# A change to a kernel

A Trainium2 kernel in raw Bass. Each change is traced through the code before it is run; then its result is given, and at the end why.

## The inputs

From the reference program:

~~~python
D_MODEL = 1024
BATCH = 1
SEQ = 1024
DEPTH = 2
A_HEADS = 8
A_HEAD_DIM = 64
A_WIDTH = A_HEADS * A_HEAD_DIM
IDX_HEADS = 8
IDX_DIM = 64
TOPK_MAX = 256
Q_BLOCK = 128
REL_BUCKETS = 32
REL_MAX_DIST = 128
B_HEADS = 4
B_KEY_DIM = 64
B_VAL_DIM = 128
B_KEY_WIDTH = B_HEADS * B_KEY_DIM
B_VAL_WIDTH = B_HEADS * B_VAL_DIM
GATE_RANK = 16
GATE_NORMALIZER = 16.0
GLA_CHUNK = 64
LRU_WIDTH = D_MODEL
LRU_BLOCKS = 4
LRU_BLOCK_DIM = LRU_WIDTH // LRU_BLOCKS
CONV_WIDTH = 4
LRU_C = 8.0
EPS = 1e-6
N_EVEN = (DEPTH + 1) // 2
N_ODD = DEPTH // 2
EVEN_SPLIT_SIZES = (
    A_WIDTH, A_WIDTH, A_WIDTH, A_WIDTH,
    IDX_HEADS * IDX_DIM, IDX_DIM, IDX_HEADS,
    B_KEY_WIDTH, B_KEY_WIDTH, B_VAL_WIDTH,
    B_VAL_WIDTH, GATE_RANK,
)
EVEN_IN = sum(EVEN_SPLIT_SIZES)
MIX_WIDTH_EVEN = A_WIDTH + B_VAL_WIDTH
kernel_name = "hybrid_dsa_gla_rglru_sandwich"
_drawn_inputs = setup_inputs
def setup_inputs(seed: int = 0) -> dict:
    key = jax.random.key(seed)
    ks = jax.random.split(key, 20)
    f32 = jnp.float32
    def nrm(k, shape, scale):
        return jax.random.normal(k, shape, f32) * scale
    u = jax.random.uniform(ks[16], (N_ODD, LRU_WIDTH), f32, 0.9, 0.999)
    a0 = u ** (1.0 / LRU_C)
    return {
        'x': nrm(ks[0], (BATCH, SEQ, D_MODEL), 1.0),
        'rel_bias': nrm(ks[1], (REL_BUCKETS, A_HEADS), 0.2),
        'pre_norm': 1.0 + nrm(ks[2], (DEPTH, D_MODEL), 0.05),
        'post_norm': 1.0 + nrm(ks[3], (DEPTH, D_MODEL), 0.05),
        'even_w_in': nrm(ks[4], (N_EVEN, D_MODEL, EVEN_IN), D_MODEL ** -0.5),
        'even_gate_w2': nrm(ks[5], (N_EVEN, GATE_RANK, B_KEY_WIDTH), GATE_RANK ** -0.5),
        'even_gate_b2': nrm(ks[6], (N_EVEN, B_KEY_WIDTH), 0.1),
        'even_w_out': nrm(ks[7], (N_EVEN, MIX_WIDTH_EVEN, D_MODEL), MIX_WIDTH_EVEN ** -0.5),
        'odd_w_in': nrm(ks[8], (N_ODD, D_MODEL, 2 * LRU_WIDTH), D_MODEL ** -0.5),
        'odd_conv_w': nrm(ks[9], (N_ODD, CONV_WIDTH, LRU_WIDTH), CONV_WIDTH ** -0.5),
        'odd_conv_b': nrm(ks[10], (N_ODD, LRU_WIDTH), 0.02),
        'odd_w_a': nrm(ks[11], (N_ODD, LRU_BLOCKS, LRU_BLOCK_DIM, LRU_BLOCK_DIM), LRU_BLOCK_DIM ** -0.5),
        'odd_b_a': nrm(ks[12], (N_ODD, LRU_WIDTH), 0.02),
        'odd_w_x': nrm(ks[13], (N_ODD, LRU_BLOCKS, LRU_BLOCK_DIM, LRU_BLOCK_DIM), LRU_BLOCK_DIM ** -0.5),
        'odd_b_x': nrm(ks[14], (N_ODD, LRU_WIDTH), 0.02),
        'odd_lambda': jnp.log(a0) - jnp.log1p(-a0),
        'odd_w_out': nrm(ks[15], (N_ODD, LRU_WIDTH, D_MODEL), LRU_WIDTH ** -0.5),
    }
def setup_inputs(seed=0):
    import zlib
    import numpy as np
    out = dict(_drawn_inputs(seed))
    spreads = {}
    factors = {'rel_bias': 3.087, 'odd_b_a': 22.387, 'odd_b_x': 8.0}
    for name, (base, spread) in spreads.items():
        noise = np.random.default_rng([zlib.crc32(name.encode()), seed]).standard_normal(out[name].shape)
        drawn = base * np.exp(spread * noise) if base else spread * noise
        out[name] = __import__('jax').numpy.asarray(drawn.astype(out[name].dtype))
    for name, factor in factors.items():
        out[name] = (out[name] * factor).astype(out[name].dtype)
    return out
~~~

## The kernel

This version passes the check below. Parts that the changes do not touch are left out, as marked.

~~~python
from contextlib import ExitStack, contextmanager
import numpy as np
import concourse.bass as bass
from concourse import mybir
F32 = mybir.dt.float32
F32R = mybir.dt.float32r
BF16 = mybir.dt.bfloat16
I32 = mybir.dt.int32
ALU = mybir.AluOpType
ACT = mybir.ActivationFunctionType
P = 128
T = 1024
D = 1024
NT = T // P
KD = D // P
HALF = 512
A_HEADS, A_DIM = 8, 64
PAIRS = A_HEADS // 2
TOPK = 256
B_HEADS, B_KEY, B_VAL = 4, 64, 128
CHUNK = 64
NCH = T // CHUNK
RANK = 16
BUCKETS, MAX_DIST = 32, 128
NEAR = 2 * P
LRU_BLOCKS = 4
EPS = 1e-6
LRU_C = 8.0
NEG = -3.0e38
AQ, AK, AV, AG = 0, 512, 1024, 1536
IQ, IK, BQ, BV, BG, BLR = 2048, 2560, 2632, 3144, 3656, 4168
IW_BLR_AT = 96
QBS = list(range(TOPK // P, NT))
GROUPS = ([2, 5, 7], [3, 4, 6])
COL = {qb: n for n, qb in enumerate(GROUPS[0] + GROUPS[1])}
BITS = 31
LOGIT_SCALE = (A_DIM ** -0.5, 1.0)
def pieces(w):
    return (1, w) if w <= HALF else (2, w // 2)
class Tally:
    def __init__(self, sem):
        self.sem, self.n = sem, 0
    def __call__(self, ins, by=1):
        ins.then_inc(self.sem, by)
        self.n = self.n + by
        return ins
@contextmanager
def rounds(eng, count, *per_round):
    bases = [t.n for t, _ in per_round]
    with eng.Fori(0, count) as i:
        for (t, step), base in zip(per_round, bases):
            t.n = base + i * step
        yield i
    for (t, step), base in zip(per_round, bases):
        t.n = base + count * step
def build(nc, x, rel_bias, pre_norm, post_norm, even_w_in, even_gate_w2, gate_b2, even_w_out,
          odd_w_in, odd_channels, odd_w_a, odd_w_x, odd_w_out, near_buckets, out):
    ctx = ExitStack()
    KB = 1024
    BASE = 16512
    R0, R1, R2, R3 = BASE, BASE + 64 * KB, BASE + 128 * KB, BASE + 168 * KB
    R4 = R3 + 39424
    def at(name, shape, dt, offset):
        return nc.alloc_sbuf_tensor_at(name, shape, dt, offset=offset)
    def dram(name, shape):
        return nc.dram_tensor(name, shape, F32).ap()
    def sem(name):
        return ctx.enter_context(nc.semaphore(name))
# ... lines 69 to 73 left out
    xc = at("xc", [P, 2, T], F32, R0 + 32 * KB)
    xcH = at("xcH", [P, 2, T], F32R, R0 + 40 * KB)
# ... lines 76 to 108 left out
    def score_of(qb):
        return score[:, sc_off[qb]:sc_off[qb] + (qb + 1) * P]
    def mask_of(qb):
        return mask[:, mk_off[qb]:mk_off[qb] + (qb + 1) * P]
# ... lines 113 to 117 left out
    SM = R1 + 40 * KB + 256
# ... lines 119 to 167 left out
    t_r = at("t_r", [P, T], F32, R3 + 12 * KB)
    t_i = at("t_i", [P, T], F32, R3 + 16 * KB)
    t_a = at("t_a", [P, T], F32, R3 + 20 * KB)
    t_t = at("t_t", [P, T], F32, R3 + 24 * KB)
    silu_g = at("silu_g", [P, 2, T], F32, R0 + 56 * KB)
    xr = at("xr", [P, T + 4], F32, R3 + 28 * KB)
# ... lines 174 to 189 left out
    conv_w = small[:, 68:100].rearrange("p (c j) -> p c j", j=4)
    conv_b, bias_a, bias_x = small[:, 100:108], small[:, 108:116], small[:, 116:124]
    lam, lam_e, lam_p, lam_n = (small[:, 124 + 8 * n:132 + 8 * n] for n in range(4))
    lam_z = small[:, 164:172]
    ps = ctx.enter_context(nc.psum_tensor("ps", [P, 8, HALF], F32))
# ... lines 195 to 200 left out
    def row(a):
        return bass.AP(tensor=a.tensor, offset=a.offset, ap=[[0, P], [1, D]])
    C_BQK, C_BV, C_AG, C_BG, C_AV, C_PAIR, C_WOE, C_ODD, C_WOO = 4, 8, 12, 16, 20, 24, 32, 40, 56
    def dst_slot(c):
        return c % 2 if C_PAIR <= c < C_WOE else c % 4
    Q_IQ, Q_MIX, Q_IW, Q_BQK, Q_BV, Q_AG, Q_BG, Q_GATE, Q_AV, Q_PAIR = 0, 8, 10, 11, 19, 35, 43, 51, 55, 71
    def used_up(c):
        if c < C_BQK:
            return 2 * c + 2
        if c < C_BV:
            return Q_BQK + 2 * (c - C_BQK) + 2
        if c < C_AG:
            return Q_BV + NT * ((c - C_BV) // 2 + 1)
        if c < C_AV:
            return Q_AG + 2 * (c - C_AG) + 2
        return Q_AV + NT * ((c - C_AV) // 2 + 1)
    small_in = sem("small_in")
    x_in = [sem("x_in0"), sem("x_in1")]
    raw_in = [sem("raw_in0"), sem("raw_in1")]
# ... lines 220 to 246 left out
    xr_ready, conv_done, xch_done, xcl_done = sem("xr_ready"), sem("conv_done"), sem("xch_done"), sem("xcl_done")
    odd_full, xr_pad, sgg_done, silu_g_done = sem("odd_full"), sem("xr_pad"), sem("sgg_done"), sem("silu_g_done")
    gate_full, gate_sig, decay_done, tanh_done, ratio_done, mult_done, y_done = (
        sem(n) for n in ("gate_full", "gate_sig", "decay_done", "tanh_done", "ratio_done", "mult_done", "y_done"))
    x2_in, o2_out = [sem("x2_in0"), sem("x2_in1")], [sem("o2_out0"), sem("o2_out1")]
    ys_hi, ys_lo, mix2_full, post2_rms, post2_done, x2_ready = (sem(n) for n in ("ys_hi", "ys_lo", "mix2_full", "post2_rms", "post2_done", "x2_ready"))
    dve_step, act_step, pool_step, pe_step = sem("dve_step"), sem("act_step"), sem("pool_step"), sem("pe_step")
    S_BANK = [2, 4]
    def keys(qb):
        return max(NEAR, (qb + 1) * P)
    UNITS = [(e, qb) for e in range(2) for qb in range(NT)]
# ... lines 258 to 263 left out
    NU, NG = len(UNITS), len(TURNS)
    block = ctx.enter_context(nc.Block())
    @block.sync
    def _(sp):
        def load_raw(c):
            if c >= 2:
                sp.wait_ge(w_lo, c - 1)
            starts = {0: IQ, C_BQK: BQ, C_BV: BV, C_AG: AG, C_BG: BG, C_AV: AV}
            if c < C_PAIR:
                at_col = starts[c // 4 * 4] + c % 4 * P
                src = w_even[:, :, at_col:at_col + P]
            elif c < C_WOE:
                at_col = (AQ, AK)[c % 2] + (c - C_PAIR) // 2 * P
                src = w_even[:, :, at_col:at_col + P]
            elif c < C_ODD or c >= C_WOO:
                k = c - (C_WOE if c < C_ODD else C_WOO)
                w = even_w_out if c < C_ODD else odd_w_out
                sp.dma_start(raw_row[:, c % 2, :], w[0, k * P:(k + 1) * P, :]).then_inc(raw_in[c % 2], 16)
                return
            else:
                n, j = divmod(c - C_ODD, 4)
                at_col = j // 2 * D + (2 * n + j % 2) * P
                src = w_odd[:, :, at_col:at_col + P]
            sp.dma_start(raw[:, c % 2, :, :], src).then_inc(raw_in[c % 2], 16)
        def load_x(t):
            if t >= 2:
                sp.wait_ge(h_ready, t - 1)
            sp.dma_start(xt0[:, t % 2, :], x[0, t * P:(t + 1) * P, :]).then_inc(x_in[t % 2], 16)
# ... lines 292 to 317 left out
        for c in range(C_AG, C_AV):
            for hf in range(2):
                sp.wait_ge(proj_free, Q_AG + 2 * (c - C_AG) + hf + 1)
                sp.dma_start(gate_d[c - C_AG, :, hf * HALF:(hf + 1) * HALF], gst[:, hf, :]).then_inc(gate_out[hf], 16)
            if c + 3 < C_AV + 2:
                load_raw(c + 3)
# ... lines 324 to 331 left out
        for p in range(PAIRS):
# ... lines 333 to 340 left out
            for e in range(2):
# ... lines 342 to 344 left out
                for dst, half in ((qS[0:64, e, :], stH[src, 0, :]), (qS[64:P, e, :], stL[src, 0, :]),
                                  (kSH[0:64, e, :], stH[src, 1, :]), (kSH[64:P, e, :], stH[src, 1, :]),
                                  (kSL[0:64, e, :], stL[src, 1, :]), (kSL[64:P, e, :], stL[src, 1, :])):
                    sp.dma_start(dst.bitcast(F32), half.bitcast(F32)).then_inc(stacked[e], 16)
                if p:
                    sp.wait_ge(near_ready, NU * (p - 1) + NT * (e + 1))
# ... lines 351 to 373 left out
            if t >= 1 and t - 1 < NT:
                u = t - 1
                sp.wait_ge(x1_ready, u + 1)
                sp.dma_start(x1_d[u * P:(u + 1) * P, :], xt1[:, u % 2, :]).then_inc(x1_out[u % 2], 16)
        for e in range(2):
            sp.wait_ge(x1_out[e], 16 * NT // 2)
        sp.wait_ge(h1_ready, NT)
        def load_gates(n):
            for g, w in enumerate((odd_w_a, odd_w_x)):
                sp.dma_start(gw_raw[:, g, :, :], w[0, n].rearrange("(k p) e -> p k e", p=P)).then_inc(gw_in, 16)
        load_gates(0)
        for n in range(LRU_BLOCKS):
            for j in range(4):
                c = C_ODD + 4 * n + j + 2
                load_raw(c)
            if n + 1 < LRU_BLOCKS:
                sp.wait_ge(gw_lo, n + 1)
                load_gates(n + 1)
        sp.wait_ge(y_done, KD + 2)
        sp.dma_start(wpost[:, :], row(post_norm[1])).then_inc(row_in, 16)
        for t in range(2):
            sp.dma_start(xt2[:, t % 2, :], x1_d[t * P:(t + 1) * P, :]).then_inc(x2_in[t % 2], 16)
        for k in range(2, KD):
            load_raw(C_WOO + k)
        for t in range(NT):
            sp.wait_ge(x2_ready, t + 1)
            sp.dma_start(out[0, t * P:(t + 1) * P, :], tmp2[:, t % 2, :]).then_inc(o2_out[t % 2], 16)
            if t + 2 < NT:
                sp.dma_start(xt2[:, t % 2, :], x1_d[(t + 2) * P:(t + 3) * P, :]).then_inc(x2_in[t % 2], 16)
        for e in range(2):
            sp.wait_ge(o2_out[e], 16 * NT // 2)
    @block.gpsimd
    def _(pool):
        def low(c):
            pool.wait_ge(w_hi, c + 1)
            if C_WOE <= c < C_ODD or c >= C_WOO:
                k = c - (C_WOE if c < C_ODD else C_WOO)
                hi, lo = (woH, woL) if c < C_ODD else (w2oH, w2oL)
                pool.tensor_tensor(lo[:, k, :], raw_row[:, c % 2, :], hi[:, k, :].bitcast(F32), ALU.subtract).then_inc(w_lo, 1)
            else:
                s = dst_slot(c)
                pool.tensor_tensor(wL[:, s, :, :], raw[:, c % 2, :, :], wH[:, s, :, :].bitcast(F32), ALU.subtract).then_inc(w_lo, 1)
# ... lines 416 to 475 left out
        def low_pair(c, s):
            pool.wait_ge(w_hi, c + 1)
            pool.tensor_tensor(wL[:, s, :, :], raw[:, s, :, :], wH[:, s, :, :].bitcast(F32), ALU.subtract).then_inc(w_lo, 1)
        def near_bias(p, u):
            e, qb = UNITS[u]
            w = min(NEAR, (qb + 1) * P)
            if u % NT == 0:
                pool.wait_ge(near_in[e], 16 * p + 16)
            pool.wait_ge(s_masked, NU * p + u + 1)
            dst = mask_of(qb)[:, (qb + 1) * P - w:]
            pool.tensor_tensor(dst, nearm[:, qb, NEAR - w:NEAR], near[:, e, NEAR - w:NEAR], ALU.add).then_inc(near_ready, 1)
        with rounds(pool, PAIRS - 1) as p:
            for u in range(NU):
# ... lines 489 to 508 left out
        def low_odd(c, s):
            pool.wait_ge(w_hi, c + 1)
            pool.tensor_tensor(wL[:, s, :, :], raw[:, s % 2, :, :], wH[:, s, :, :].bitcast(F32), ALU.subtract).then_inc(w_lo, 1)
        def low_gates(n):
            pool.wait_ge(gw_hi, n + 1)
            pool.tensor_tensor(gwL[:, :, :, :], gw_raw[:, :, :, :], gwH[:, :, :, :].bitcast(F32), ALU.subtract).then_inc(gw_lo, 1)
        def odd_weights(n, last):
            low_odd(C_ODD + 4 * n + 2, 2)
            low_odd(C_ODD + 4 * n + 3, 3)
            low_gates(n)
            if not last:
                low_odd(C_ODD + 4 * n + 4, 0)
                low_odd(C_ODD + 4 * n + 5, 1)
# ... lines 522 to 533 left out
    def _(act):
        def high(c):
            act.wait_ge(raw_in[c % 2], 16 * (c // 2 + 1))
            if C_WOE <= c < C_ODD or c >= C_WOO:
                k = c - (C_WOE if c < C_ODD else C_WOO)
                if c < C_ODD:
                    act.wait_ge(proj_full, Q_PAIR + 4 * PAIRS)
                else:
                    act.wait_ge(odd_full, 5 + 8 * LRU_BLOCKS)
                act.activation((woH if c < C_ODD else w2oH)[:, k, :], raw_row[:, c % 2, :], ACT.Copy).then_inc(w_hi, 1)
                return
            if 4 <= c < C_PAIR + 2:
                act.wait_ge(proj_full, used_up(c - 4))
            act.activation(wH[:, dst_slot(c), :, :], raw[:, c % 2, :, :], ACT.Copy).then_inc(w_hi, 1)
        steps = Tally(act_step)
        def own(ins):
            steps(ins)
            act.wait_ge(act_step, steps.n)
        def square(t, tile, ss, junk):
            own(act.activation(junk[:, :], tile, ACT.Square, accum_out=ss[:, t:t + 1]))
        def root(t, ss, done):
            act.activation(rms[:, t:t + 1], ss[:, t:t + 1], ACT.Sqrt, bias=epst, scale=1.0 / D).then_inc(done, 1)
# ... lines 556 to 559 left out
        def norm0(t):
            act.wait_ge(x_in[t % 2], 16 * (t // 2 + 1))
            square(t, xt0[:, t % 2, :], ssq, junk0)
            root(t, ssq, rms_ready)
# ... lines 564 to 593 left out
        for hf in range(2):
# ... lines 595 to 650 left out
        for t in range(NT + 1):
            if t < NT:
                act.wait_ge(kn_full, t + 1)
                if t >= 2:
                    act.wait_ge(u_full, 2 * (t - 1))
                act.activation(kn[:, t % 2, :, :], ps[:, t % 2, 0:2 * P].rearrange("p (a n) -> p a n", a=2), ACT.Copy).then_inc(kn_ready, 1)
            if t:
                u = t - 1
# ... lines 659 to 663 left out
                for h in range(B_HEADS):
                    ins = act.activation(gjunk[:, h, :], ps[:, b, h * B_VAL:(h + 1) * B_VAL], ACT.Square,
                                         accum_out=gssq[:, u * B_HEADS + h:u * B_HEADS + h + 1])
                ins.then_inc(o_out, 1)
        act.wait_ge(o_out, NT)
        act.activation(grms, gssq, ACT.Sqrt, bias=epst, scale=1.0 / B_VAL).then_inc(o_out, 1)
        for s in range(2):
            high(C_AV + 2 * s + 2)
            high(C_AV + 2 * s + 3)
            for t in range(NT):
                q = Q_AV + NT * s + t
                act.wait_ge(proj_full, q + 1)
                act.activation(v[:, t, s * NEAR:(s + 1) * NEAR], ps[:, q % 2, 0:NEAR], ACT.Copy).then_inc(proj_free, 1)
        act.wait_ge(par_in, 16)
        own(act.activation(lam_e, lam, ACT.Abs))
        act.activation(lam_e, lam_e, ACT.Exp, scale=-1.0).then_inc(lam_1, 1)
        act.sem_inc(turn_out, 2)
        act.sem_inc(gate_sig, 1)
        def split_pair(f):
            j, hf = divmod(f, 2)
            act.activation(stH[:, j, hf * HALF:(hf + 1) * HALF], ps[:, 0, :], ACT.Copy, scale=LOGIT_SCALE[j]).then_inc(proj_high, 1)
        for f in range(4):
            act.wait_ge(proj_full, Q_PAIR + f + 1)
            split_pair(f)
        def high_pair(c, s, p):
            act.wait_ge(raw_in[s], 16 * (C_PAIR // 2 + p + 2))
            act.wait_ge(proj_full, Q_PAIR + 2 * (c - C_PAIR - 1))
            act.activation(wH[:, s, :, :], raw[:, s, :, :], ACT.Copy).then_inc(w_hi, 1)
        def attention(p, last):
            for u in range(NU + 1):
# ... lines 694 to 712 left out
                if u:
                    for g in per_unit[u - 1]:
                        first, m = TURNS[g]
                        act.wait_ge(turn_full, 3 + NG * p + g + 1)
                        act.wait_ge(pv_done, NG * p + g + 1)
                        act.activation(pT[:, g % 2, 0:m * P], ps[:, (1, 6)[g % 2], 0:m * P], ACT.Copy).then_inc(turn_out, 1)
        with rounds(act, PAIRS - 1) as p:
            attention(p, False)
        attention(PAIRS - 1, True)
        for k in range(KD):
            act.wait_ge(gt_in[k % 2], 16 * (k // 2 + 1))
            if k >= 2:
                act.wait_ge(mix_done, k - 1)
            act.activation(sg[:, k % 2, :], gt[:, k % 2, :], ACT.Sigmoid).then_inc(sig_done, 1)
        high(C_ODD)
        high(C_ODD + 1)
        act.wait_ge(mix_done, KD)
        def split_mix(t):
            if t >= 2:
                act.wait_ge(mix_full, t - 1)
            act.activation(msH[:, t % 2, :, :], mixT[:, :, t * P:(t + 1) * P], ACT.Copy).then_inc(ms_hi, 1)
        split_mix(0)
        split_mix(1)
        for t in range(NT + 1):
            if t < NT:
                b = S_BANK[t % 2]
                act.wait_ge(mix_full, t + 1)
                own(act.activation(junk2[:, :].rearrange("p (b w) -> p b w", b=2), ps[:, b:b + 2, :], ACT.Square, accum_out=ssq[:, t:t + 1]))
                root(t, ssq, post_rms)
                if t + 2 < NT:
                    split_mix(t + 2)
                act.wait_ge(x1_ready, t + 1)
                square(t, xt1[:, t % 2, :], ssq, junk2)
                root(t, ssq, rms1_ready)
            if t:
                u = t - 1
                act.wait_ge(h1_turned, u + 1)
                act.activation(h1H[:, :, u * P:(u + 1) * P], ps[:, 6:8, :].rearrange("p b (k n) -> p (b k) n", n=P),
                               ACT.Copy).then_inc(h1h_done, 1)
        act.wait_ge(xr_pad, 1)
        def high_odd(c, s, n):
            act.wait_ge(odd_full, 3 + 2 * (c - C_ODD - 2))
            act.activation(wH[:, s, :, :], raw[:, s % 2, :, :], ACT.Copy).then_inc(w_hi, 1)
        def odd_block(n, last):
            act.wait_ge(raw_in[0], 16 * (2 * n + C_ODD // 2 + 2))
            high_odd(C_ODD + 4 * n + 2, 2, n)
            act.wait_ge(raw_in[1], 16 * (2 * n + C_ODD // 2 + 2))
            high_odd(C_ODD + 4 * n + 3, 3, n)
            act.wait_ge(gw_in, 32 * n + 32)
            act.wait_ge(gate_full, 1 + 4 * n)
            act.activation(gwH[:, :, :, :], gw_raw[:, :, :, :], ACT.Copy).then_inc(gw_hi, 1)
            for j in range(2):
                for hf in range(2):
                    act.wait_ge(odd_full, 5 + 8 * n + 2 * j + hf + 1)
                    act.wait_ge(conv_done, 1 + 2 * n + j)
                    act.activation(xr[:, 3 + hf * HALF:3 + (hf + 1) * HALF], ps[:, hf, :], ACT.Copy).then_inc(xr_ready, 1)
                act.wait_ge(conv_done, 1 + 2 * n + j + 1)
                act.activation(xcH[:, j, :], xc[:, j, :], ACT.Copy).then_inc(xch_done, 1)
            if not last:
                act.wait_ge(raw_in[0], 16 * (2 * n + C_ODD // 2 + 3))
                high_odd(C_ODD + 4 * n + 4, 0, n)
            for j in range(2):
                act.wait_ge(y_done, 2 * n + j + 1)
                for hf in range(2):
                    act.wait_ge(odd_full, 5 + 8 * n + 4 + 2 * j + hf + 1)
                    act.activation(silu_g[:, j, hf * HALF:(hf + 1) * HALF], ps[:, hf, :], ACT.Sigmoid).then_inc(sgg_done, 1)
                if not last and j == 0:
                    act.wait_ge(raw_in[1], 16 * (2 * n + C_ODD // 2 + 3))
                    high_odd(C_ODD + 4 * n + 5, 1, n)
            for j in range(2):
                J = 2 * n + j
                act.wait_ge(y_done, J + 2)
                for g, dst, bias in ((0, t_r, bias_a), (1, t_i, bias_x)):
                    act.wait_ge(gate_full, 1 + 4 * n + 2 * j + g + 1)
                    b = S_BANK[g]
                    act.activation(dst[:, :].rearrange("p (b w) -> p b w", b=2), ps[:, b:b + 2, :], ACT.Sigmoid,
                                   bias=bias[:, bass.ds(J, 1)]).then_inc(gate_sig, 1)
                act.wait_ge(gate_sig, 1 + 4 * n + 2 * j + 1)
                act.activation(t_a[:, :], t_r[:, :], ACT.Exp, scale=lam_n[:, bass.ds(J, 1)]).then_inc(decay_done, 1)
                act.activation(t_t[:, :], t_r[:, :], ACT.Tanh, scale=lam_p[:, bass.ds(J, 1)]).then_inc(tanh_done, 1)
                act.wait_ge(ratio_done, J + 1)
                act.activation(t_r[:, :], t_t[:, :], ACT.Sqrt).then_inc(mult_done, 1)
        act.wait_ge(lam_3, 1)
        with rounds(act, LRU_BLOCKS - 1) as n:
            odd_block(n, False)
        odd_block(LRU_BLOCKS - 1, True)
        for k in range(KD):
            high(C_WOO + k)
        act.wait_ge(y_done, KD + 2)
        def split_y(t):
            if t >= 2:
                act.wait_ge(mix2_full, t - 1)
            act.activation(ysH[:, t % 2, :, :], y[:, :, t * P:(t + 1) * P], ACT.Copy).then_inc(ys_hi, 1)
        split_y(0)
        split_y(1)
        for t in range(NT):
            b = S_BANK[t % 2]
            act.wait_ge(mix2_full, t + 1)
            own(act.activation(junk3[:, :].rearrange("p (b w) -> p b w", b=2), ps[:, b:b + 2, :], ACT.Square, accum_out=ssq[:, t:t + 1]))
            root(t, ssq, post2_rms)
            if t + 2 < NT:
                split_y(t + 2)
    @block.vector
    def _(dve):
        steps = Tally(dve_step)
        def own(ins):
            steps(ins)
            dve.wait_ge(dve_step, steps.n)
        dve.sem_inc(s_masked, NT)
        dve.sem_inc(out_done, 1)
# ... lines 823 to 846 left out
        for hf in range(2):
# ... lines 848 to 855 left out
        for qb in QBS:
            w = (qb + 1) * P
            for h in range(A_HEADS):
                dve.wait_ge(relu_done, n + 1)
                if h == 0:
                    dve.tensor_scalar(score_of(qb), relu[:, n % 2, 0:w], wq[:, qb, h:h + 1], None, ALU.mult).then_inc(acc_done, 1)
                else:
                    dve.wait_ge(acc_done, n)
                    dve.scalar_tensor_tensor(score_of(qb), relu[:, n % 2, 0:w], wq[:, qb, h:h + 1], score_of(qb),
                                             ALU.mult, ALU.add).then_inc(acc_done, 1)
                n += 1
        dve.wait_ge(diag_done, len(QBS))
# ... lines 868 to 871 left out
        own(dve.tensor_copy(bit_i[:, 0:BITS - 1], bitf[:, 1:BITS]))
        def count(qb, threshold, op, dst):
            j = COL[qb]
            return steps(dve.tensor_scalar(junk1[:, j % 3, 0:(qb + 1) * P], score_of(qb), threshold, None, op, ALU.add,
                                           accum_out=dst[:, j:j + 1]))
        for g in range(2):
            for qb in GROUPS[g]:
                count(qb, 0.0, ALU.is_ge, cnt)
            dve.wait_ge(dve_step, steps.n)
        own(dve.tensor_scalar(rej[:, :], cnt[:, :], float(TOPK), -1.0, ALU.is_lt, ALU.mult))
        own(dve.tensor_scalar(cand[:, :], rej[:, :], 1 << 30, None, ALU.bitwise_xor))
        def settle(g, i, more):
            cols = slice(3 * g, 3 * g + 3)
            own(dve.tensor_scalar(rej[:, cols], cnt[:, cols], float(TOPK), bitf[:, i], ALU.is_lt, ALU.mult))
            if more:
                own(dve.scalar_tensor_tensor(cand[:, cols], cand[:, cols], bit_i[:, i], rej[:, cols],
                                             ALU.bitwise_xor, ALU.bitwise_xor))
            else:
                own(dve.tensor_tensor(cand[:, cols], cand[:, cols], rej[:, cols], ALU.bitwise_xor))
        for g in range(2):
            for qb in GROUPS[g]:
                count(qb, cand_f[:, COL[qb]:COL[qb] + 1], ALU.is_ge, cnt)
            dve.wait_ge(dve_step, steps.n)
        with rounds(dve, BITS - 1, (steps, 10)) as i:
            for g in range(2):
# ... lines 897 to 901 left out
        for g in range(2):
            for qb in GROUPS[g]:
                count(qb, cand_f[:, COL[qb]:COL[qb] + 1], ALU.is_gt, cnt)
            dve.wait_ge(dve_step, steps.n)
        own(dve.tensor_scalar(need[:, :], cnt[:, :], -1.0, float(TOPK), ALU.mult, ALU.add))
        for qb in QBS:
# ... lines 908 to 915 left out
        for hf in range(2):
# ... lines 917 to 932 left out
        for t in range(NT):
# ... lines 934 to 939 left out
            for c in (2 * t, 2 * t + 1):
# ... lines 941 to 947 left out
                for pr in range(2):
                    for e in range(2):
                        rows = slice(64 * e, 64 * e + 64)
                        ins = dve.scalar_tensor_tensor(state[rows, (c + 1) % 4, pr, :], state[rows, c % 4, pr, :],
                                                       decay[rows, pr, c:c + 1],
                                                       ps[rows, 6 + c % 2, pr * 2 * B_VAL + e * B_VAL:pr * 2 * B_VAL + (e + 1) * B_VAL],
                                                       ALU.mult, ALU.add)
                ins.then_inc(st_ready, 1)
        dve.wait_ge(o_out, NT + 1)
        dve.reciprocal(grstd, grms).then_inc(gla_norm, 1)
        dve.wait_ge(lam_1, 1)
        own(dve.tensor_scalar(lam_p, lam_e, 2.0, None, ALU.add))
# ... lines 960 to 969 left out
        own(dve.tensor_scalar(lam_n, lam_p, -LRU_C, None, ALU.mult))
        dve.tensor_scalar(lam_p, lam_p, LRU_C, None, ALU.mult).then_inc(lam_3, 1)
        def low_pair_result(f):
            j, hf = divmod(f, 2)
            cols = slice(hf * HALF, (hf + 1) * HALF)
            dve.scalar_tensor_tensor(stL[:, j, cols], ps[:, 0, :], LOGIT_SCALE[j], stH[:, j, cols].bitcast(F32),
                                     ALU.mult, ALU.subtract).then_inc(proj_free, 1)
# ... lines 977 to 980 left out
        def attention(p, last):
            for u in range(NU + 2):
                s = u % 2
                if u < NU:
# ... lines 985 to 998 left out
                    dve.wait_ge(s_masked, NT + NU * p + u + 1)
                    dve.tensor_scalar(nmx[:, s:s + 1], mx[:, s:s + 1], -1.0, None, ALU.mult).then_inc(max_ready, 1)
                if not last and u >= 5 and u % 4 == 1 and u // 4 - 1 < 4:
                    f = u // 4 - 1
# ... lines 1003 to 1008 left out
                if u >= 2:
# ... lines 1010 to 1012 left out
                    cols = a_nat[:, qb, :].rearrange("p (a e n) -> p a e n", e=2, n=A_DIM)[:, bass.ds(p, 1), e, :]
                    dve.tensor_scalar(cols, ps[:, 7:8, e * A_DIM:(e + 1) * A_DIM], rl[:, r:r + 1], None, ALU.mult).then_inc(out_done, 1)
        with rounds(dve, PAIRS - 1, (steps, NU)) as p:
            attention(p, False)
# ... lines 1017 to 1023 left out
        dve.wait_ge(row_in, 32)
        def after(t, full_rms, xt, tmp, x_in_sems, posts, xs, wait_out=None):
            b = S_BANK[t % 2]
            dve.wait_ge(full_rms, t + 1)
            own(dve.reciprocal(rstd[:, t:t + 1], rms[:, t:t + 1]))
            if wait_out is not None:
                wait_out()
            dve.scalar_tensor_tensor(tmp[:, t % 2, :].rearrange("p (b w) -> p b w", b=2), ps[:, b:b + 2, :], rstd[:, t:t + 1],
                                     wpost[:, :].rearrange("p (b w) -> p b w", b=2), ALU.mult, ALU.mult).then_inc(posts, 1)
            dve.wait_ge(posts, t + 1)
            dve.wait_ge(x_in_sems[t % 2], 16 * (t // 2 + 1))
            dst = xt if wait_out is None else tmp
            dve.tensor_tensor(dst[:, t % 2, :], xt[:, t % 2, :], tmp[:, t % 2, :], ALU.add).then_inc(xs, 1)
        for t in range(NT + 1):
            if t < NT:
                after(t, post_rms, xt1, tmp1, x1_in, post_done, x1_ready)
                dve.wait_ge(rms1_ready, t + 1)
                own(dve.reciprocal(rstd[:, t:t + 1], rms[:, t:t + 1]))
                if t >= 2:
                    dve.wait_ge(h1_turned, t - 1)
                dve.scalar_tensor_tensor(hn1[:, t % 2, :], xt1[:, t % 2, :], rstd[:, t:t + 1], wpre1[:, :],
                                         ALU.mult, ALU.mult).then_inc(h1_ready, 1)
            if t:
                u = t - 1
                dve.wait_ge(h1h_done, u + 1)
                toks = slice(u * P, (u + 1) * P)
                dve.tensor_tensor(h1L[:, :, toks], ps[:, 6:8, :].rearrange("p b (k n) -> p (b k) n", n=P),
                                  h1H[:, :, toks].bitcast(F32), ALU.subtract).then_inc(h1l_done, 1)
        dve.memset(xr[:, 0:3], 0.0).then_inc(xr_pad, 1)
        dve.wait_ge(mix_full, NT)
        with rounds(dve, LRU_BLOCKS, (steps, 2 * 3 + 2 * 5)) as n:
            for j in range(2):
                J = bass.ds(2 * n + j, 1)
                dve.wait_ge(xr_ready, 4 * n + 2 * j + 2)
                own(dve.tensor_scalar(xc[:, j, :], xr[:, 0:T], conv_w[:, J, 0], conv_b[:, J], ALU.mult, ALU.add))
                for i in range(1, 4):
                    ins = dve.scalar_tensor_tensor(xc[:, j, :], xr[:, i:i + T], conv_w[:, J, i], xc[:, j, :], ALU.mult, ALU.add)
                    if i < 3:
                        own(ins)
                    else:
                        ins.then_inc(conv_done, 1)
            for j in range(2):
                dve.wait_ge(xch_done, 2 * n + j + 1)
                dve.wait_ge(gate_full, 1 + 4 * n)
                dve.tensor_tensor(xcL[:, j, :], xc[:, j, :], xcH[:, j, :].bitcast(F32), ALU.subtract).then_inc(xcl_done, 1)
            for j in range(2):
                for hf in range(2):
                    cols = slice(hf * HALF, (hf + 1) * HALF)
                    dve.wait_ge(sgg_done, 4 * n + 2 * j + hf + 1)
                    dve.tensor_tensor(silu_g[:, j, cols], ps[:, hf, :], silu_g[:, j, cols], ALU.mult).then_inc(silu_g_done, 1)
            for j in range(2):
                dve.wait_ge(tanh_done, 2 * n + j + 1)
                own(dve.tensor_scalar(t_r[:, :], t_t[:, :], 1.0, None, ALU.add))
                own(dve.reciprocal(t_r[:, :], t_r[:, :]))
                dve.scalar_tensor_tensor(t_t[:, :], t_t[:, :], 2.0, t_r[:, :], ALU.mult, ALU.mult).then_inc(ratio_done, 1)
                dve.wait_ge(gate_sig, 1 + 4 * n + 2 * j + 2)
                own(dve.tensor_tensor(t_i[:, :], t_i[:, :], xc[:, j, :], ALU.mult))
                dve.wait_ge(mult_done, 2 * n + j + 1)
                own(dve.tensor_tensor(t_i[:, :], t_i[:, :], t_r[:, :], ALU.mult))
                dve.wait_ge(decay_done, 2 * n + j + 1)
                yt = y[:, bass.ds(2 * n + j, 1), :].rearrange("p a n -> p (a n)")
                own(dve.tensor_tensor_scan(yt, t_a[:, :], t_i[:, :], 0.0, ALU.mult, ALU.add))
                dve.tensor_tensor(yt, yt, silu_g[:, j, :], ALU.mult).then_inc(y_done, 1)
        dve.wait_ge(row_in, 48)
        for t in range(NT):
            def stored():
                if t >= 2:
                    dve.wait_ge(o2_out[t % 2], 16 * (t // 2))
            after(t, post2_rms, xt2, tmp2, x2_in, post2_done, x2_ready, stored)
    @block.tensor
    def _(pe):
        steps = Tally(pe_step)
        def own(ins):
            steps(ins)
            pe.wait_ge(pe_step, steps.n)
        def three(dst, lhs, rhs, k, nk):
            (lH, lL), (rH, rL) = lhs, rhs
            pe.matmul(dst, lH, rH, start=k == 0, stop=False)
            pe.matmul(dst, lH, rL, start=False, stop=False)
            return pe.matmul(dst, lL, rH, start=False, stop=k == nk - 1)
        def weights_first(bank, weights, hf, xs=(hH, hL), ks=range(KD)):
            cols = slice(hf * HALF, (hf + 1) * HALF)
            for k in ks:
                last = three(ps[:, bank, :], [w[:, k, :] for w in weights], [h[:, k, cols] for h in xs], k, KD)
            return last
        def column_chunk(c, s, q, parity):
            pe.wait_ge(w_lo, c + 1)
            for hf in range(2):
                pe.wait_ge(proj_free, q + hf - 1)
                weights_first((parity + hf) % 2, (wH[:, s], wL[:, s]), hf).then_inc(proj_full, 1)
# ... lines 1114 to 1116 left out
        pe.wait_ge(w2_in, 48)
        pe.matmul(ps[0:A_HEADS, 7, 0:3 * P], reltab[:, :], nbt[:, :], start=True, stop=True).then_inc(bias_sum, 1)
        pe.wait_ge(const_done, 3)
        def turn_h(t, src, first_bank, full):
            for k in range(KD):
                last = pe.transpose(ps[:, first_bank + k // 4, k % 4 * P:(k % 4 + 1) * P], src[:, t % 2, k * P:(k + 1) * P], ident[:, :])
            last.then_inc(full, 1)
# ... lines 1124 to 1137 left out
        for hf in range(2):
# ... lines 1139 to 1148 left out
        def stacked_product(b, w, q, kh, kl):
            banks, wb = pieces(w)
            for i in range(banks):
                pe.matmul(ps[:, b + i, 0:wb], q, kh[:, i * wb:(i + 1) * wb], start=True, stop=False)
                last = pe.matmul(ps[:, b + i, 0:wb], q, kl[:, i * wb:(i + 1) * wb], start=False, stop=True)
            return last
        n = 0
        for qb in QBS:
            for h in range(A_HEADS):
                if n >= 2:
                    pe.wait_ge(relu_done, n - 1)
                stacked_product(S_BANK[n % 2], (qb + 1) * P, iqS[:, h, qb * P:(qb + 1) * P], ikH, ikL).then_inc(sc_full, 1)
                n += 1
        for c in range(C_BQK, C_BV):
            column_chunk(c, c % 4, Q_BQK + 2 * (c - C_BQK), Q_BQK % 2)
        def tokens_first(s, q0, parity, c0):
            pe.wait_ge(w_lo, c0 + 2)
            for t in range(NT):
                pe.wait_ge(proj_free, q0 + t - 1)
                toks = slice(t * P, (t + 1) * P)
                for k in range(KD):
                    last = three(ps[:, (parity + t) % 2, 0:NEAR], (hH[:, k, toks], hL[:, k, toks]),
                                 (wH[:, 2 * s:2 * s + 2, k, :], wL[:, 2 * s:2 * s + 2, k, :]), k, KD)
                last.then_inc(proj_full, 1)
# ... lines 1173 to 1179 left out
        for pr in range(2):
            for hf in range(2):
                q = Q_GATE + 2 * pr + hf
                pe.wait_ge(proj_free, q - 1)
                pe.matmul(ps[:, q % 2, :], w2[rank_rows, pr, :], iwblr[rank_rows, hf * HALF:(hf + 1) * HALF],
                          start=True, stop=True).then_inc(proj_full, 1)
        pe.wait_ge(proj_free, Q_AV)
        pe.wait_ge(decs_ready, 2)
# ... lines 1188 to 1235 left out
        def pair_part(f, part, c):
            j, hf = divmod(f, 2)
            return weights_first(0, (wH[:, j], wL[:, j]), hf, ks=range(2 * part, 2 * part + 2))
# ... lines 1239 to 1299 left out
        def out_tile(t, s, mh, ml, woh, wol, lo_done, freed, full):
            pe.wait_ge(lo_done, t + 1)
            if freed is not None:
                pe.wait_ge(freed, t - 1)
            for hf in range(2):
                cols = slice(hf * HALF, (hf + 1) * HALF)
                for k in range(KD):
                    last = three(ps[:, S_BANK[s] + hf, :], (mh[:, s, k, :], ml[:, s, k, :]), (woh[:, k, cols], wol[:, k, cols]), k, KD)
            last.then_inc(full, 1)
        def turn_h1(t, s):
            pe.wait_ge(h1_ready, t + 1)
            if not (isinstance(t, int) and t == 0):
                pe.wait_ge(h1l_done, t)
            for k in range(KD):
                last = pe.transpose(ps[:, 6 + k // 4, k % 4 * P:(k % 4 + 1) * P], hn1[:, s, k * P:(k + 1) * P], ident[:, :])
            last.then_inc(h1_turned, 1)
# ... lines 1316 to 1359 left out
_WHOLE = ["x", "rel_bias", "pre_norm", "post_norm", "even_w_in", "even_gate_w2", "even_w_out", "odd_w_in",
          "odd_w_a", "odd_w_x", "odd_w_out"]
def laid_out(inputs):
    arrays = {name: np.ascontiguousarray(inputs[name]) for name in _WHOLE}
    def columns(a):
        a = np.asarray(a)
        return np.moveaxis(a.reshape(*a.shape[:-1], -1, P), (-1, -2), (0, 1)).reshape(P, -1)
    arrays["odd_channels"] = np.ascontiguousarray(np.concatenate(
        [columns(inputs[n][0]) for n in ("odd_conv_w", "odd_conv_b", "odd_b_a", "odd_b_x", "odd_lambda")], axis=1))
    arrays["gate_b2"] = np.ascontiguousarray(columns(inputs["even_gate_b2"][0]))
    arrays["near_buckets"] = near_bucket_table()
    return arrays
# ... lines 1372 to 1384 left out
def kernel(**inputs):
# ... lines 1386 to 1390 left out
    for name, a in arrays.items():
        feeds[f"in_{name}"] = a
        args[name] = nc.dram_tensor(f"in_{name}", a.shape, mybir.dt.from_np(a.dtype), kind="ExternalInput").ap()
    args["out"] = nc.dram_tensor("out_0", (1, T, D), F32, kind="ExternalOutput").ap()
# ... lines 1395 to 1398 left out
~~~

## The check

Each version is built for the chip and then run in the instruction-level simulator with its race detector on. The run must end, and the outputs must be finite and agree with the reference within bounds. A version can fail by a data race, a semaphore race, a deadlock, NaN or inf, wrong values, a read of memory that it has not written, or a refusal by the build. The simulator fills memory that was never written with NaN and refuses most reads of bytes that still belong to an earlier tile. The race detector takes semaphore waits and drains, with what follows from them, as order. Queue order serves between TensorE's matmuls and transposes, except in the row-tile case below; on another engine it does not order a compute instruction's write after an earlier compute instruction's read, whatever the distance. It also counts as data races, when nothing orders them, two engines on one PSUM bank and 32-partition quadrant, reads included; two matmuls from different row tiles of one tiling mode into one bank and quadrant; and two Pool instructions in which different Q7 cores both read or both write the same 16 partitions, the cores being counted from each operand's start partition. A wait on an engine's compute instruction covers its earlier compute instructions. Most reads of SBUF or PSUM bytes last written under another tensor's name are refused, padding included.

## Change 1, to the kernel above

~~~diff
--- before.py
+++ after.py
@@ -389,12 +389,12 @@
             if n + 1 < LRU_BLOCKS:
                 sp.wait_ge(gw_lo, n + 1)
                 load_gates(n + 1)
+        for k in range(2, KD):
+            load_raw(C_WOO + k)
         sp.wait_ge(y_done, KD + 2)
         sp.dma_start(wpost[:, :], row(post_norm[1])).then_inc(row_in, 16)
         for t in range(2):
             sp.dma_start(xt2[:, t % 2, :], x1_d[t * P:(t + 1) * P, :]).then_inc(x2_in[t % 2], 16)
-        for k in range(2, KD):
-            load_raw(C_WOO + k)
         for t in range(NT):
             sp.wait_ge(x2_ready, t + 1)
             sp.dma_start(out[0, t * P:(t + 1) * P, :], tmp2[:, t % 2, :]).then_inc(o2_out[t % 2], 16)
@@ -753,51 +753,88 @@
         def high_odd(c, s, n):
             act.wait_ge(odd_full, 3 + 2 * (c - C_ODD - 2))
             act.activation(wH[:, s, :, :], raw[:, s % 2, :, :], ACT.Copy).then_inc(w_hi, 1)
-        def odd_block(n, last):
-            act.wait_ge(raw_in[0], 16 * (2 * n + C_ODD // 2 + 2))
-            high_odd(C_ODD + 4 * n + 2, 2, n)
-            act.wait_ge(raw_in[1], 16 * (2 * n + C_ODD // 2 + 2))
-            high_odd(C_ODD + 4 * n + 3, 3, n)
+        def gates_of(n, j):
+            J = 2 * n + j
+            act.wait_ge(y_done, J + 2)
+            for g, dst, bias in ((0, t_r, bias_a), (1, t_i, bias_x)):
+                act.wait_ge(gate_full, 1 + 4 * n + 2 * j + g + 1)
+                b = S_BANK[g]
+                act.activation(dst[:, :].rearrange("p (b w) -> p b w", b=2), ps[:, b:b + 2, :], ACT.Sigmoid,
+                               bias=bias[:, bass.ds(J, 1)]).then_inc(gate_sig, 1)
+            act.wait_ge(gate_sig, 1 + 4 * n + 2 * j + 1)
+            act.activation(t_a[:, :], t_r[:, :], ACT.Exp, scale=lam_n[:, bass.ds(J, 1)]).then_inc(decay_done, 1)
+            act.activation(t_t[:, :], t_r[:, :], ACT.Tanh, scale=lam_p[:, bass.ds(J, 1)]).then_inc(tanh_done, 1)
+        def root_of(n, j):
+            act.wait_ge(ratio_done, 2 * n + j + 1)
+            act.activation(t_r[:, :], t_t[:, :], ACT.Sqrt).then_inc(mult_done, 1)
+        def xr_of(n, j):
+            for hf in range(2):
+                act.wait_ge(odd_full, 5 + 8 * n + 2 * j + hf + 1)
+                act.wait_ge(conv_done, 1 + 2 * n + j)
+                act.activation(xr[:, 3 + hf * HALF:3 + (hf + 1) * HALF], ps[:, hf, :], ACT.Copy).then_inc(xr_ready, 1)
+        def xch_of(n, j):
+            act.wait_ge(gate_full, 1 + 4 * n)
+            act.wait_ge(conv_done, 1 + 2 * n + j + 1)
+            act.activation(xcH[:, j, :], xc[:, j, :], ACT.Copy).then_inc(xch_done, 1)
+        def second_weights(n):
+            for m in (2, 3):
+                act.wait_ge(raw_in[m % 2], 16 * (2 * n + C_ODD // 2 + 2))
+                high_odd(C_ODD + 4 * n + m, m, n)
+        def gate_weights(n):
             act.wait_ge(gw_in, 32 * n + 32)
             act.wait_ge(gate_full, 1 + 4 * n)
             act.activation(gwH[:, :, :, :], gw_raw[:, :, :, :], ACT.Copy).then_inc(gw_hi, 1)
+        def next_weights(n, j):
+            act.wait_ge(raw_in[j], 16 * (2 * n + C_ODD // 2 + 3))
+            high_odd(C_ODD + 4 * n + 4 + j, j, n)
+        def silu_of(n, j):
+            act.wait_ge(y_done, 2 * n + j + 1)
+            for hf in range(2):
+                act.wait_ge(odd_full, 5 + 8 * n + 4 + 2 * j + hf + 1)
+                act.activation(silu_g[:, j, hf * HALF:(hf + 1) * HALF], ps[:, hf, :], ACT.Sigmoid).then_inc(sgg_done, 1)
+        def ahead(n, next_weights):
+            second_weights(n + 1)
+            gates_of(n, 0)
+            xr_of(n + 1, 0)
+            root_of(n, 0)
+            gates_of(n, 1)
+            xch_of(n + 1, 0)
+            xr_of(n + 1, 1)
+            root_of(n, 1)
+            gate_weights(n + 1)
+            xch_of(n + 1, 1)
             for j in range(2):
-                for hf in range(2):
-                    act.wait_ge(odd_full, 5 + 8 * n + 2 * j + hf + 1)
-                    act.wait_ge(conv_done, 1 + 2 * n + j)
-                    act.activation(xr[:, 3 + hf * HALF:3 + (hf + 1) * HALF], ps[:, hf, :], ACT.Copy).then_inc(xr_ready, 1)
-                act.wait_ge(conv_done, 1 + 2 * n + j + 1)
-                act.activation(xcH[:, j, :], xc[:, j, :], ACT.Copy).then_inc(xch_done, 1)
-            if not last:
-                act.wait_ge(raw_in[0], 16 * (2 * n + C_ODD // 2 + 3))
-                high_odd(C_ODD + 4 * n + 4, 0, n)
-            for j in range(2):
-                act.wait_ge(y_done, 2 * n + j + 1)
-                for hf in range(2):
-                    act.wait_ge(odd_full, 5 + 8 * n + 4 + 2 * j + hf + 1)
-                    act.activation(silu_g[:, j, hf * HALF:(hf + 1) * HALF], ps[:, hf, :], ACT.Sigmoid).then_inc(sgg_done, 1)
-                if not last and j == 0:
-                    act.wait_ge(raw_in[1], 16 * (2 * n + C_ODD // 2 + 3))
-                    high_odd(C_ODD + 4 * n + 5, 1, n)
-            for j in range(2):
-                J = 2 * n + j
-                act.wait_ge(y_done, J + 2)
-                for g, dst, bias in ((0, t_r, bias_a), (1, t_i, bias_x)):
-                    act.wait_ge(gate_full, 1 + 4 * n + 2 * j + g + 1)
-                    b = S_BANK[g]
-                    act.activation(dst[:, :].rearrange("p (b w) -> p b w", b=2), ps[:, b:b + 2, :], ACT.Sigmoid,
-                                   bias=bias[:, bass.ds(J, 1)]).then_inc(gate_sig, 1)
-                act.wait_ge(gate_sig, 1 + 4 * n + 2 * j + 1)
-                act.activation(t_a[:, :], t_r[:, :], ACT.Exp, scale=lam_n[:, bass.ds(J, 1)]).then_inc(decay_done, 1)
-                act.activation(t_t[:, :], t_r[:, :], ACT.Tanh, scale=lam_p[:, bass.ds(J, 1)]).then_inc(tanh_done, 1)
-                act.wait_ge(ratio_done, J + 1)
-                act.activation(t_r[:, :], t_t[:, :], ACT.Sqrt).then_inc(mult_done, 1)
+                if next_weights:
+                    next_weights(n + 1, j)
+                silu_of(n + 1, j)
         act.wait_ge(lam_3, 1)
-        with rounds(act, LRU_BLOCKS - 1) as n:
-            odd_block(n, False)
-        odd_block(LRU_BLOCKS - 1, True)
-        for k in range(KD):
+        second_weights(0)
+        xr_of(0, 0)
+        gate_weights(0)
+        xch_of(0, 0)
+        xr_of(0, 1)
+        xch_of(0, 1)
+        next_weights(0, 0)
+        silu_of(0, 0)
+        next_weights(0, 1)
+        silu_of(0, 1)
+        for_weights = LRU_BLOCKS - 2
+        with rounds(act, for_weights) as n:
+            ahead(n, next_weights)
+        ahead(for_weights, None)
+        n = LRU_BLOCKS - 1
+        for k in range(2):
             high(C_WOO + k)
+        gates_of(n, 0)
+        high(C_WOO + 2)
+        root_of(n, 0)
+        high(C_WOO + 3)
+        gates_of(n, 1)
+        high(C_WOO + 4)
+        high(C_WOO + 5)
+        root_of(n, 1)
+        high(C_WOO + 6)
+        high(C_WOO + 7)
         act.wait_ge(y_done, KD + 2)
         def split_y(t):
             if t >= 2:
@@ -1051,39 +1088,47 @@
                                   h1H[:, :, toks].bitcast(F32), ALU.subtract).then_inc(h1l_done, 1)
         dve.memset(xr[:, 0:3], 0.0).then_inc(xr_pad, 1)
         dve.wait_ge(mix_full, NT)
-        with rounds(dve, LRU_BLOCKS, (steps, 2 * 3 + 2 * 5)) as n:
-            for j in range(2):
-                J = bass.ds(2 * n + j, 1)
-                dve.wait_ge(xr_ready, 4 * n + 2 * j + 2)
-                own(dve.tensor_scalar(xc[:, j, :], xr[:, 0:T], conv_w[:, J, 0], conv_b[:, J], ALU.mult, ALU.add))
-                for i in range(1, 4):
-                    ins = dve.scalar_tensor_tensor(xc[:, j, :], xr[:, i:i + T], conv_w[:, J, i], xc[:, j, :], ALU.mult, ALU.add)
-                    if i < 3:
-                        own(ins)
-                    else:
-                        ins.then_inc(conv_done, 1)
+        def convolve(n, j):
+            J = bass.ds(2 * n + j, 1)
+            dve.wait_ge(xr_ready, 4 * n + 2 * j + 2)
+            own(dve.tensor_scalar(xc[:, j, :], xr[:, 0:T], conv_w[:, J, 0], conv_b[:, J], ALU.mult, ALU.add))
+            for i in range(1, 4):
+                ins = dve.scalar_tensor_tensor(xc[:, j, :], xr[:, i:i + T], conv_w[:, J, i], xc[:, j, :], ALU.mult, ALU.add)
+                if i < 3:
+                    own(ins)
+                else:
+                    ins.then_inc(conv_done, 1)
+        def split_and_silu(n):
             for j in range(2):
                 dve.wait_ge(xch_done, 2 * n + j + 1)
-                dve.wait_ge(gate_full, 1 + 4 * n)
                 dve.tensor_tensor(xcL[:, j, :], xc[:, j, :], xcH[:, j, :].bitcast(F32), ALU.subtract).then_inc(xcl_done, 1)
             for j in range(2):
                 for hf in range(2):
                     cols = slice(hf * HALF, (hf + 1) * HALF)
                     dve.wait_ge(sgg_done, 4 * n + 2 * j + hf + 1)
                     dve.tensor_tensor(silu_g[:, j, cols], ps[:, hf, :], silu_g[:, j, cols], ALU.mult).then_inc(silu_g_done, 1)
+        def recur(n, j):
+            dve.wait_ge(tanh_done, 2 * n + j + 1)
+            own(dve.tensor_tensor(t_r[:, :], t_a[:, :], t_a[:, :], ALU.mult))
+            dve.scalar_tensor_tensor(t_t[:, :], t_r[:, :], 1.0, t_t[:, :], ALU.add, ALU.mult).then_inc(ratio_done, 1)
+            dve.wait_ge(gate_sig, 1 + 4 * n + 2 * j + 2)
+            own(dve.tensor_tensor(t_i[:, :], t_i[:, :], xc[:, j, :], ALU.mult))
+            dve.wait_ge(mult_done, 2 * n + j + 1)
+            own(dve.tensor_tensor(t_i[:, :], t_i[:, :], t_r[:, :], ALU.mult))
+            dve.wait_ge(decay_done, 2 * n + j + 1)
+            yt = y[:, bass.ds(2 * n + j, 1), :].rearrange("p a n -> p (a n)")
+            own(dve.tensor_tensor_scan(yt, t_a[:, :], t_i[:, :], 0.0, ALU.mult, ALU.add))
+            dve.tensor_tensor(yt, yt, silu_g[:, j, :], ALU.mult).then_inc(y_done, 1)
+        for j in range(2):
+            convolve(0, j)
+        split_and_silu(0)
+        with rounds(dve, LRU_BLOCKS - 1, (steps, 2 * 3 + 2 * 4)) as n:
             for j in range(2):
-                dve.wait_ge(tanh_done, 2 * n + j + 1)
-                own(dve.tensor_scalar(t_r[:, :], t_t[:, :], 1.0, None, ALU.add))
-                own(dve.reciprocal(t_r[:, :], t_r[:, :]))
-                dve.scalar_tensor_tensor(t_t[:, :], t_t[:, :], 2.0, t_r[:, :], ALU.mult, ALU.mult).then_inc(ratio_done, 1)
-                dve.wait_ge(gate_sig, 1 + 4 * n + 2 * j + 2)
-                own(dve.tensor_tensor(t_i[:, :], t_i[:, :], xc[:, j, :], ALU.mult))
-                dve.wait_ge(mult_done, 2 * n + j + 1)
-                own(dve.tensor_tensor(t_i[:, :], t_i[:, :], t_r[:, :], ALU.mult))
-                dve.wait_ge(decay_done, 2 * n + j + 1)
-                yt = y[:, bass.ds(2 * n + j, 1), :].rearrange("p a n -> p (a n)")
-                own(dve.tensor_tensor_scan(yt, t_a[:, :], t_i[:, :], 0.0, ALU.mult, ALU.add))
-                dve.tensor_tensor(yt, yt, silu_g[:, j, :], ALU.mult).then_inc(y_done, 1)
+                recur(n, j)
+                convolve(n + 1, j)
+            split_and_silu(n + 1)
+        for j in range(2):
+            recur(LRU_BLOCKS - 1, j)
         dve.wait_ge(row_in, 48)
         for t in range(NT):
             def stored():
~~~

### Trace

1. Hunks, in order.
 (a) SP: `load_raw(C_WOO + k)` for k=2..7 moves ahead of `wait_ge(y_done, KD + 2)`; touches `raw_row`, `raw_in`, `w_lo`.
 (b) ACT: `odd_block` is cut into helpers, with block n+1's xr, xcH, weight splits and silu interleaved with block n's gates; touches `xr`, `xcH`, `wH`, `gwH`, `silu_g`, `t_r/t_i/t_a/t_t`, banks 0-5. `xch_of` gains a `gate_full` wait. The `high(C_WOO+k)` calls are spread through the last block's gates.
 (c) DVE: `convolve(n+1,j)` follows `recur(n,j)`; the `gate_full` wait before xcL goes; the ratio formula changes; the step tally becomes 2*3+2*4 over 3 rounds.

2. Formula. Old: `t_t` = 2t/(1+t), t = tanh(s), a = exp(-s). New: `t_r = t_a*t_a`, then `(t_r + 1.0) * t_t` = (1+e^{-2s})·tanh(s) = 1-e^{-2s}. The old value is 2tanh/(1+tanh) = 1-e^{-2s}, identical. `lam_n` is `lam_p` times -LRU_C and `lam_p` is then scaled by LRU_C, so both use the same s. The result is nonnegative before Sqrt. No NaN enters.

3. Does `recur` read `t_a` too early, since its `decay_done` wait is later? `wait_ge(tanh_done, 2n+j+1)` is on the Tanh, which ACT issues after the Exp; a wait on a compute instruction covers the engine's earlier compute instructions. It also covers ACT's reads of `t_r`, so DVE may overwrite `t_r`. The product goes through `own`, so the next instruction sees it. Sqrt into `t_r` waits `ratio_done`, after DVE's last read of `t_r`. Closed.

4. DVE tally. `convolve` has 1+2=3 owned instructions. `recur` has 4: square, t_i·xc, t_i·t_r, scan. A round holds 2·3+2·4=14, the declared step. The prologue adds 6 and the epilogue 8 outside the loop as plain integers. Closed.

5. Counts of blocks. ACT: prologue block 0; `rounds(act, 2)` gives n=0,1, starting blocks 1 and 2; `ahead(2, None)` starts block 3; then the gates of block 3. DVE: prologue 0; rounds n=0,1,2 with recur n and convolve n+1; then recur 3. `next_weights` runs for 0,1,2, giving chunks 4, 5, 8, 9, 12 and 13 in the right places. The w_hi order per block is +2, +3, +4, +5, as Pool's `odd_weights` consumes it, with gates between.

6. Weight waits. `second_weights(1)`: chunk 6 waits `raw_in[0]` ≥ 16(2+20+2)=384, and C_ODD+6=46 gives 46//2+1=24, so 384. `odd_full` ≥ 3+2·4=11, which is 5+6, silu half of chunk 2 finished; chunk 7 needs 13. Both were met before `silu_of(0,·)` ended. The load of chunk 6 needs SP past `gw_lo` 1 and w_lo past chunk 4, which follow from `gate_weights(0)` and `next_weights(0,0)` already issued. `next_weights(0,0)`: raw_in 16·23, `odd_full` ≥ 7, xr chunk 0 finished. No cycle.

7. Trip n=0 of `ahead`, ACT against DVE. ACT: `gates_of(0,0)` waits y_done ≥ 2, the start value implied by 8 products ending at KD+2. `xr_of(1,0)` waits conv_done ≥ 3 = 1 + two convolutions of block 0. It also waits `odd_full` ≥ 14, so TensorE must reach block 1's first chunk.
 TensorE's block order is left out. The old ACT did silu before any gate, so the silu products cannot sit behind gates that need `gate_sig`; the second gate pair needs only `gates_of(0,0)`, already issued. In block order TensorE reaches xr of block 1.
 `root_of(0,0)` needs ratio_done 1; DVE's `recur(0,0)` supplies it without needing anything later, then takes mult_done. `gates_of(0,1)` needs y_done 3, from that recur. `xch_of(1,0)` needs gate_full 5 and conv_done 4; `convolve(1,0)` needs xr_ready 6, from `xr_of(1,0)`. `xr_of(1,1)` needs conv_done 4. `root_of(0,1)` needs ratio_done 2 from `recur(0,1)`. `gate_weights(1)` needs gate_full 5. `xch_of(1,1)` needs conv_done 5 from `convolve(1,1)`, whose xr_ready 8 is given. silu_of(1,0) needs y_done 3. No cycle. The middle trip n=1 shifts every count uniformly.

8. Is xc overwritten while read? `convolve(1,0)` writes `xc[:,0]`. Earlier readers: ACT's xcH copy (DVE waited xch_done), DVE's xcL subtraction and `t_i*xc` in `recur(0,0)`, both before later owned waits. `xc[:,1]` is written only after `recur(0,1)`. `xr` is rewritten only after conv_done covers its last reader.

9. The removed `gate_full` wait guarded `xcL[:, j]` against TensorE reads of block n-1's gates. Now `xch_of` waits `gate_full, 1+4n` before its copy, and DVE waits the resulting `xch_done`; the order follows through ACT. `xcH` is covered directly.

10. PSUM. Gates use banks 2-5, xr and silu banks 0-1. Gates of block n+1 cannot start before `xch_done` of n+1, and both `xch_of(n+1,·)` follow `gates_of(n,1)` on ACT, so the previous readers are complete. Bank 0-1 reuse after silu needs TensorE's own `silu_g_done` wait, in unprinted lines; ACT's old gate waits did not supply that order either, so nothing was taken away.

11. `t_*` reuse: `gates_of(n,1)` waits y_done 2n+3, after DVE's last use of `t_a`, `t_i`, `t_r`; ACT's Sqrt read of `t_t` precedes that through mult_done. `silu_g[:, j]` is rewritten after y_done 2n+2+j+1, the product of block n, j. Closed.

12. Tail. SP loads C_WOO and +1 in the n=3 loop as before. k=2 waits w_lo ≥ 57, Pool's low of C_WOO, which follows ACT's first `high`. ACT's `high(C_WOO+2)` sits between `gates_of(3,0)` and `root_of(3,0)`, needing only that chain, not y. `raw_in` reuse is ordered: each load waits for the low that follows ACT's wait. Would the early `w2oH`/`w2oL` writes hit live bytes? Their offsets are left out. `high` waits `odd_full` ≥ 37, releasing h1 and the odd weights, together large enough for the 64 KB; xc, xcH and silu_g lie at R0+32K upward and are not released by it. An overlap there would be a race, but no printed line shows one. Pool's order after `odd_weights` is partly left out as well.

13. Weighing: formula, tallies, counts and hand-offs close. The riskiest new access is the early `w2oH` write, closed as far as printed by `act.wait_ge(odd_full, 5 + 8 * LRU_BLOCKS)`; next is the xcL write, closed by `xch_of`'s `gate_full` wait. What remains lies in unprinted TensorE and Pool order and buffer offsets. The forecast is that it passes.

Verdict before the run: it passes the check (chance of passing: 82 in 100).

### Result

The version passed the check.

## Why change 1 passed

A near version failed with a data race:

~~~text
RaceCondition: Single-core race (core 0)
READ(t_r_136) without proper synchronization with prior op WRITE(t_r_136) which is DVE instruction #981, but this READ is only synchronized with DVE instructions through #978.
Prior Instruction I-3756 : DVE TensorTensor wait:S[tanh_done]>=R[DVE_tmp_3753] out=[dt.float32@t_r_136_set:[[1024, 128], [1, 1024]]] in=[dt.float32@t_a_138_set:[[1024, 128], [1, 1024]], dt.float32@t_a_138_set:[[1024, 128], [1, 1024]]] op=AluOpType.mult  update:S[dve_step]++1
[cut]
~~~

From that version to this one:

~~~diff
--- before.py
+++ after.py
@@ -390,10 +390,10 @@
                 sp.wait_ge(gw_lo, n + 1)
                 load_gates(n + 1)
+        for k in range(2, KD):
+            load_raw(C_WOO + k)
         sp.wait_ge(y_done, KD + 2)
         sp.dma_start(wpost[:, :], row(post_norm[1])).then_inc(row_in, 16)
         for t in range(2):
             sp.dma_start(xt2[:, t % 2, :], x1_d[t * P:(t + 1) * P, :]).then_inc(x2_in[t % 2], 16)
-        for k in range(2, KD):
-            load_raw(C_WOO + k)
         for t in range(NT):
             sp.wait_ge(x2_ready, t + 1)
@@ -1123,5 +1123,5 @@
             convolve(0, j)
         split_and_silu(0)
-        with rounds(dve, LRU_BLOCKS - 1, (steps, 2 * 2 + 2 * 4)) as n:
+        with rounds(dve, LRU_BLOCKS - 1, (steps, 2 * 3 + 2 * 4)) as n:
             for j in range(2):
                 recur(n, j)
~~~

The change reorders DVE work around `own`, whose wait uses a tally. Inside `rounds`, `t.n = base + i * step` sets that tally, so the declared step must equal the increments that the tally counts per trip, here those of the owned instructions; this rule comes from the code.

Per j, `convolve` owns three (the `tensor_scalar` and i=1,2) and the new `recur` owns four: the square, `t_i`·`xc`, `t_i`·`t_r` and the scan. Two j make 14, which `2 * 3 + 2 * 4` declares. The kernel before the change also matched: its five owned per j in the recurrence gave `2 * 3 + 2 * 5`, 16.

The near version declared `2 * 2 + 2 * 4`, 12. Trip 0 is right. In trip 1 the first `own` waits for base+13 while trip 0 already left base+14, so the wait holds nothing back; trip 2 is four short. The message shows this: the write of `t_r` by the `TensorTensor` mult of `t_a` with itself (`I-3756`, DVE #981) is followed by a read ordered only through #978. The reader is likely the `scalar_tensor_tensor` forming `(t_r + 1.0) * t_t`; the message as printed does not name it. The Trainium skill's VectorE page says that the pipeline drain does not make a same-engine read-after-write safe, so the wait is needed.

The other hunk, the SP loads, has no part in this race. It removes a second fault that the message does not report: with the loads behind `sp.wait_ge(y_done, KD + 2)`, ACT's `high(C_WOO + 2)` would wait for a load that needs all of y, while `root_of(n, 0)` of the last block, which y needs, stands behind that `high`.

The trace in hindsight. The forecast was right. Step 4 decided it: three owned in `convolve`, four in `recur`, 14 per round, exactly the sum the near version got wrong. Step 3 leaned on that `own` wait for the `t_r` read. Steps 7 and 10 rested on left-out TensorE order, and step 12 on unprinted offsets of `w2oH`/`w2oL` and left-out Pool order; its "large enough for the 64 KB" was a guess. The passing run settles those doubts for the simulator only; a chip run was not run.

To carry over. When work moves into or out of a loop whose semaphore tally is declared per trip, recount the increments in the new body and compare them with the declared step; a short step shows only from the second trip on.
